# A change to a kernel

A Trainium2 kernel in raw Bass. Each change is traced through the code before it is run; then its result is given, and at the end why.

## The inputs

From the reference program:

~~~python
D_MODEL = 1024
BATCH = 1
SEQ = 256
DEPTH = 1
GRID_W = 64
CTX_LEN = 256
N_BRANCH = 3
BRANCH_WIDTH = D_MODEL // 2
POOL_WINDOWS = (2, 4, 8, 16)
POOL_GROUPS = len(POOL_WINDOWS)
POOL_GROUP_DIM = BRANCH_WIDTH // POOL_GROUPS
DIFF_HEAD_DIM = 64
DIFF_HEADS = BRANCH_WIDTH // (2 * DIFF_HEAD_DIM)
DIFF_V_DIM = 2 * DIFF_HEAD_DIM
DIFF_QK_WIDTH = DIFF_HEADS * 2 * DIFF_HEAD_DIM
DIFF_V_WIDTH = DIFF_HEADS * DIFF_V_DIM
ROPE_AXIS_FREQS = DIFF_HEAD_DIM // 4
ROPE_THETA = 10000.0
Q_BLOCK = 128
RWKV_HEAD = 64
RWKV_HEADS = BRANCH_WIDTH // RWKV_HEAD
RWKV_WIDTH = RWKV_HEADS * RWKV_HEAD
DECAY_LORA = 64
AAA_LORA = 64
GATE_LORA = 128
RWKV_SPLITS = (RWKV_WIDTH, RWKV_WIDTH, RWKV_WIDTH, 2 * DECAY_LORA, 2 * AAA_LORA, GATE_LORA)
RWKV_IN = 3 * RWKV_WIDTH + 2 * DECAY_LORA + 2 * AAA_LORA + GATE_LORA
IN_SPLITS = (BRANCH_WIDTH, DIFF_QK_WIDTH, DIFF_QK_WIDTH, DIFF_V_WIDTH, RWKV_IN, N_BRANCH * D_MODEL)
N_GROUPS = 4
EXPERTS_PER_GROUP = 8
TOP_K = 2
N_MOD = 6
def setup_inputs(seed=0):
    out = dict(first_inputs(seed))
    for name, value in second_inputs(seed + 1).items():
        if name != "x":
            out[name + "_2"] = value
    return out
def setup_inputs(seed=0):
    import zlib
    import numpy as np
    out = dict(_drawn_inputs(seed))
    spreads = {}
    factors = {'norm1_g': 2.801,
     'pool_scale': 2.903,
     'q_norm_g': 6.383,
     'k_norm_g': 5.819,
     'lambda_qk': 8.0,
     'subln_g': 4.424,
     'decay_w2': 4.473,
     'aaa_a2': 3.102,
     'k_k': 3.183,
     'gn_w': 6.814,
     'gn_b': 7.977,
     'mla_q_norm_2': 8.0,
     'mla_kv_norm_2': 8.0,
     'na_rel_bias_2': 28.394,
     'swa_sinks_2': 56.404}
    for name, (base, spread) in spreads.items():
        noise = np.random.default_rng([zlib.crc32(name.encode()), seed]).standard_normal(out[name].shape)
        drawn = base * np.exp(spread * noise) if base else spread * noise
        out[name] = jnp.asarray(drawn.astype(out[name].dtype))
    for name, factor in factors.items():
        out[name] = (out[name] * factor).astype(out[name].dtype)
    return out
~~~

## The kernel

This version passes the check below. Parts that the changes do not touch are left out, as marked.

~~~python
import math
from contextlib import ExitStack
import numpy as np
import concourse.bass as bass
from concourse import mybir
F32 = mybir.dt.float32
U32 = mybir.dt.uint32
I32 = mybir.dt.int32
ALU = mybir.AluOpType
ACT = mybir.ActivationFunctionType
AX = mybir.AxisListType.X
P = 128
# ... lines 13 to 23 left out
CH = 64
NCH = T // CH
NE, NG, EPG = 32, 4, 8
# ... lines 27 to 34 left out
NEG = -1e30
# ... lines 36 to 41 left out
SPARE = ROUTES // (SLOTS + 1)
# ... lines 43 to 63 left out
def constants():
# ... lines 65 to 72 left out
    c["restart"] = np.tile((np.arange(T) % CH != 0).astype(np.float32), (P, 1))
    a, b = (np.arange(P) % 64)[:, None], np.arange(64)[None, :]
    bd = (a // 32 == b // 32)
    stack, diag = [], []
    for d in range(2):
        before = a < b if d == 0 else a > b
        upto = a <= b if d == 0 else a >= b
# ... lines 80 to 86 stand in the diff
    c["tri"] = (i < j).astype(np.float32)
    c["iota"] = np.tile(np.arange(SLOTS, dtype=np.float32), (P, 1))
    q, k = np.arange(SEQ)[:, None], np.arange(SEQ)[None, :]
    far = np.where(np.abs(q - k) <= 128, 0.0, NEG).astype(np.float32)
    seen = np.zeros((P, CTX), np.float32)
    c["swa"] = np.concatenate([seen, far[:P], seen, far[P:]], 1)
    c["number"] = np.arange(P, dtype=np.float32)[:, None]
    cnt = []
    for w in POOL_WINDOWS:
        lo = np.clip(np.arange(SEQ) - w // 2, 0, SEQ - 1)
        hi = np.clip(np.arange(SEQ) + w // 2 - 1, 0, SEQ - 1)
        cnt.append(1.0 / (hi - lo + 1))
    c["cnt"] = np.tile(np.concatenate(cnt).astype(np.float32), (P, 1))
# ... lines 100 to 151 left out
class Side:
    def __init__(self, nc, eng, name, full, back, chain, reads, named):
        self.nc, self.eng, self.name = nc, eng, name
        self.full, self.back, self.chain = full, back, chain
        self.reads, self.named = reads, named
        self.n_back = self.n_chain = self.n_read = 0
        self.own = {}
        self.base, self.it, self.step = {}, None, {}
    def at(self, key, value):
        if self.it is None or key not in self.step:
            return value
        return value + self.it * self.step[key]
    def take(self):
        bank, n = self.reads[self.n_read]
        self.n_read += 1
        self.eng.wait_ge(self.full, self.at("full", n))
        return bank
    def gives(self, ins):
        ins.then_inc(self.back, 1)
        self.n_back += 1
        self.eng.wait_ge(self.back, self.at("back_" + self.name, self.n_back))
    def given(self, ins):
        ins.then_inc(self.back, 1)
        self.n_back += 1
# ... lines 176 to 184 left out
def build(nc, dram, out):
    with ExitStack() as ctx:
# ... lines 187 to 189 left out
        def S(name):
            if name not in sems:
                sems[name] = ctx.enter_context(nc.semaphore(name))
            return sems[name]
# ... lines 194 to 217 left out
        banks = [ctx.enter_context(nc.psum_tensor(f"bank{i}", [P, 512], F32)) for i in range(8)]
        H = Ht[:, :].rearrange("p (k t) -> p k t", k=KD)
        A = At[:, 0:KD * T].rearrange("p (k t) -> p k t", k=KD)
        def C(name):
            o, w = CONST_AT[name]
            return con[:, o:o + w]
# ... lines 224 to 226 left out
        def region(base, cols, pattern=None, **kw):
            v = arena[:, base:base + cols]
            return v.rearrange(pattern, **kw) if pattern else v
        slots_x = [ring[:, i * TILE:(i + 1) * TILE] if i < RING else region(EXTRA + (i - RING) * TILE, TILE)
                   for i in range(BODY)]
        id2 = C("eye64")
        ident, ones, blk = C("ident"), C("ones"), C("blk")
# ... lines 234 to 236 left out
        back = {n: S(f"{n}_gave_back") for n in ("act", "dve")}
# ... lines 238 to 278 left out
        TMP = 22784
        cumt, e1, e2, e3, e4 = (region(TMP + 512 * i, 512) for i in range(5))
        dch = small[:, 0:64].rearrange("p (x c) -> p x c", x=8)
        g_out = A[:, 0:4, 0:CTX]
        SC = {}
        for hh, (stack, power, seed) in enumerate(((15360, 20736, 23808), (16384, 21760, 24064))):
            SC[hh] = dict(
# ... lines 286 to 292 stand in the diff
        UV = [region(22784 + 512 * d, 512, "p (j h n) -> p j h n", j=4, h=2) for d in range(2)]
        wkv = sw[:, 1024:1536].rearrange("p (d j n) -> p d j n", d=2, j=4)
        HALVES = (slice(0, 64), slice(64, 128))
        AHEAD = range(0, NCH // 2 + 1)
        def chunks(step):
            return [step, 3 - step] if step < NCH // 2 else [step, NCH - 1 - (step - 4)]
        def decay_of(step):
            c = chunks(step)
            at = small[:, c[0]:c[0] + 1]
            return bass.AP(at.tensor, at.offset, [at.ap[0], (4 * NCH + c[1] - c[0], 2), (NCH, 4), (0, 64)])
# ... lines 303 to 327 left out
        before, item_row = region(4936, NE), region(4968, SPARE + 1)
# ... lines 329 to 385 left out
        def keys_at(x):
            lo, hi = (512 * (x - 1), 4096 + 512 * (x - 1)) if x else (19456, 19968)
            at = region(lo, 1)
            return [bass.AP(at.tensor, at.offset + CH * z, [at.ap[0], (hi - lo, 2), (2 * CH, NCH // 2), (1, CH)]) for z in range(2)]
        def rate_and_key(x):
            return keys_at(x) if x < 4 else keys_at(x)[::-1]
        def key_pair(x, c):
            lo, hi = (512 * (x - 1), 4096 + 512 * (x - 1)) if x else (19456, 19968)
            return region((lo if c < NCH // 2 else hi) + 2 * CH * (c % (NCH // 2)), 2 * CH)
# ... lines 395 to 402 left out
        def pair(u, base, qk, nk, pv, to, bias=None, sink=None, comb=False, need=()):
            return dict(work(u, base), qk=qk, nk=nk, pv=pv, out=to, bias=bias, sink=sink, comb=comb, need=need)
        HALF = HALVES
        def diff_pairs():
            out = []
            for h in range(4):
                for qt in range(2):
                    qs = slice(qt * P, (qt + 1) * P)
                    out.append(pair(len(out), ATT, [(q_in[r, h, qs], k_in[r, h, :]) for r in HALF], T,
                                    [lambda x, h=h: v_in[:, x, h * P:(h + 1) * P]], w1a[:, h, qs], comb=True))
            return out
        def behind_zeros(part):
            return bass.AP(no_bias.tensor, no_bias.offset, [no_bias.ap[0], (part.offset - no_bias.offset, 2), (1, SEQ)])
        def even_pairs():
# ... lines 417 to 419 left out
            for hp in range(4):
                for i in range(4):
                    nk, qs = T if i >= 2 else CTX, slice(i * P, (i + 1) * P)
                    out.append(pair(len(out), base, [(qf[0:96, h, qs], kf[0:96, h, 0:nk]) for h in (2 * hp, 2 * hp + 1)],
                                    nk, heads(mv, hp), osb[:, hp, qs]))
            for hp in range(4):
                for i in range(4):
                    nk, qs = T if i >= 2 else CTX, slice(i * P, (i + 1) * P)
                    bias = [behind_zeros(nab[:, h, (i - 2) * SEQ:(i - 1) * SEQ]) for h in (2 * hp, 2 * hp + 1)] if i >= 2 else None
                    out.append(pair(len(out), base, [(naq[r, hp, qs], nak[r, hp, 0:nk]) for r in HALF],
# ... lines 430 to 432 left out
        def swa_pairs():
            out = []
            for j in range(8):
                for qt in range(2):
                    qs = slice(qt * P, (qt + 1) * P)
                    band = swa_c[:, qt * T:(qt + 1) * T].rearrange("p (s t) -> p s t", s=2)
                    out.append(pair(len(out), ATT2, [(oq[r, j, qs], okk[r, :]) for r in HALF], T,
# ... lines 440 to 444 left out
        def barrier(side, name, k):
            me = side if isinstance(side, str) else side.name
            eng = {"pe": nc.tensor, "act": nc.scalar, "dve": nc.vector}[me]
            if me != "pe":
                if side.n_back:
                    eng.wait_ge(side.back, side.n_back)
                if side.n_chain:
                    eng.wait_ge(side.chain, side.n_chain)
            eng.nop().then_inc(S(f"{me}_at_phase"), 1)
# ... lines 454 to 457 left out
        def _(pe):
# ... lines 459 to 467 left out
            def job(reader, own=False):
                b = 7 if own else st["rr"] % st["banks"]
                st["rr"] += not own
                if last_user[b] is not None:
                    who, n = last_user[b]
                    pe.wait_ge(st["back"][who], at("back_" + who, n))
                return b, reader
            def done(j, last):
                b, reader = j
                last.then_inc(st["full"], 1)
                st["n"] += 1
                gave[reader] += 1
                last_user[b] = (reader, gave[reader])
                reads[reader].append((banks[b], st["n"]))
# ... lines 482 to 485 left out
            def unit(n=1):
# ... lines 487 to 492 left out
                if o + n == UPT:
                    st["free"].append(st["n"] + 1)
# ... lines 495 to 498 left out
            def mm(o, l, r, start, stop, **kw):
                return nc.tensor.matmul(o, l, r, start=start, stop=stop, **kw)
# ... lines 501 to 630 left out
            def attention(name, pairs, between=lambda u: None):
# ... lines 632 to 634 left out
                for u in range(n + 3):
                    if u < n:
# ... lines 637 to 645 left out
                        scored[name].append(([reads["act"][-2], reads["act"][-1]], gave["act"]))
# ... lines 647 to 675 left out
            def turned_out(m):
# ... lines 677 to 684 left out
                marks.setdefault("turned_out", []).append((banks[j[0]], st["n"]))
            def ffn_down(n, name):
# ... lines 687 to 692 left out
                for m in range(KD // 2):
                    js = [None] * 7
                    for part, ks in enumerate(DOWN):
                        w = unit(UPT)
                        final = part == len(DOWN) - 1
# ... lines 698 to 701 left out
                        for x, (l, r, weights, tokens) in enumerate((
                                (lambda k: a(0, 0, k), x11, 0, 0), (lambda k: a(0, 1, k), x21, 0, 0), (s4, x22, 3, 0),
                                (s2, t2, 1, 2), (s3, t3, 2, 3), (s1, t1, 1, 1), (lambda k: a(1, 1, k), t4, 0, 4))):
                            if part == 0:
# ... lines 706 to 708 left out
                            if tokens and m == 0:
                                pe.wait_ge(S("hidden_summed_" + name), 4 * part + tokens)
# ... lines 711 to 717 left out
                        marks["down_" + name].append(st["n"])
# ... lines 719 to 764 left out
            pe.nop().then_inc(full_x, PER["n"])
# ... lines 766 to 803 left out
            for x in range(8):
# ... lines 805 to 809 left out
                rooted.append(gave["act"])
# ... lines 811 to 816 left out
                last = mm(banks[j[0]][:, 0:SEQ], C("perm64"), src, True, True)
                done(j, last)
                if x >= 4:
# ... lines 820 to 824 left out
                    keys_rooted.append(gave["act"])
# ... lines 826 to 842 left out
            for part, (wname, src) in enumerate((("w2", u_w), ("a2", u_a))):
                for jt in range(4):
# ... lines 845 to 849 left out
                    marks["lora"][part, jt] = gave["act"]
                    second_slab(AT_LORA + 4 * part + jt)
# ... lines 852 to 883 left out
            def quad(o, l, r, start=True, stop=True):
                for hh in range(2):
                    h = slice(64 * hh, 64 * hh + 64)
                    last = mm(o[h], l[h], r[h], start, stop)
                return last
            def ar(d, jt, c):
                x = 4 * d + jt
                return ARL[:, x, c - 4, :] if c >= NCH // 2 else ARC[:, x, c, :]
            def stacks(step):
                two = 128 if step >= NCH // 2 else 64
                for d in range(2):
                    js = [job("dve"), job("dve")]
                    c = chunks(step)[d]
                    for jt in range(4):
                        both = key_pair(4 * d + jt, c)
                        for part in (d, 1 - d):
                            for hh, h in enumerate(HALVES):
                                b = banks[js[hh][0]][:, :].rearrange("p (j n) -> p j n", j=4)
                                ins = mm(b[HALVES[part], jt, 0:two], both[h, CH * part:CH * part + CH],
                                         ar(d, jt, c)[h, 0:two], True, True)
                                if jt == 3 and part == 1 - d:
                                    done(js[hh], ins)
            stacks(0)
            for step in range(NCH):
                lat = step >= NCH // 2
                cs = chunks(step)
                tk = lambda c: slice(c * CH, (c + 1) * CH)
                ready = {}
                for d in range(2):
                    j = job("act")
                    for jt in range(4):
                        last = nc.tensor.transpose(banks[j[0]][:, jt * P:(jt + 1) * P], key_pair(4 * d + jt, cs[d]), ident)
                    done(j, last)
                if step not in AHEAD:
                    stacks(step)
                for hh, h in enumerate(HALVES):
                    j = job("dve")
                    b = banks[j[0]][:, 0:256].rearrange("p (j n) -> p j n", j=4)
                    for jt in range(4):
                        for d in range(2):
                            last = mm(b[HALVES[d], jt, :], ar(d, jt, cs[d])[h, 0:64], key_pair(4 * d + jt, cs[d])[h, CH * d:CH * d + CH], True, True)
                    done(j, last)
                for first in ([cs[1]] if cs[0] == cs[1] + 1 else [cs[0] - 1, cs[1]]):
                    j = job("act")
                    for jt in range(4):
                        last = nc.tensor.transpose(banks[j[0]][:, jt * P:(jt + 1) * P],
                                                   region(17408 + 512 * jt + CH * first, 2 * CH), ident)
                    done(j, last)
                values = gave["act"]
                squared, seeded, keyed, mixed = {}, {}, {}, {}
                for level in range(5):
                    for hh in range(2):
                        w = SC[hh]
                        if level == 0:
                            pe.wait_ge(S("diagonal_in"), 2 * step + hh + 1)
                        else:
                            pe.wait_ge(back["act"], squared[hh])
                        if level == 1:
                            pe.wait_ge(S("seed_in"), 2 * step + hh + 1)
                        elif level > 1:
                            pe.wait_ge(back["dve"], seeded[hh])
                        if level > 0:
                            j = job("dve")
                            b = banks[j[0]][:, 0:256].rearrange("p (j n) -> p j n", j=4)
                            for jt in range(4):
                                last = quad(b[:, jt, :], w["MA"][:, jt, 64:128], w["Pt"][:, jt, :])
                            done(j, last)
                            seeded[hh] = gave["dve"]
                        if level < 4:
                            j = job("act")
                            b = banks[j[0]][:, :].rearrange("p (j n) -> p j n", j=4)
                            for jt in range(4):
                                for d, g in enumerate(HALVES):
                                    mk = w["SK"][g, d, jt, 0:64] if level == 0 else w["MA"][g, jt, 0:64]
                                    ak = w["Ad"][g, jt, :] if level == 0 else w["MA"][g, jt, 64:128]
                                    if level < 3:
                                        mm(b[g, jt, 0:64], ak, mk, True, True)
# ... lines 961 to 966 stand in the diff
                            j = job("act")
                            b = banks[j[0]][:, 0:256].rearrange("p (j n) -> p j n", j=4)
                            for jt in range(4):
                                for d in range(2):
                                    k = HALVES[1 - d]
# ... lines 972 to 1019 stand in the diff
                    for d, jt, hh, h in each:
                        mm(y[h, d, jt, :], ar(d, jt, cs[d])[h, 64:128], wkv[h, d, jt, :], d + jt == 0, False)
                else:
                    stacks(step + 1)
                pe.wait_ge(back["act"], solved[1])
                if step < NCH - 1:
                    j = job("dve")
                    b = by_unit(j)
# ... lines 1028 to 1030 left out
                if lat:
                    for d, jt, hh, h in each:
                        last = mm(y[h, d, jt, :], SC[hh]["SK"][:, d, jt, 64:128], UV[d][:, jt, hh, :], False, d + jt == 4)
# ... lines 1034 to 1039 left out
            for half in range(2):
                j = job("dve")
                b = banks[j[0]][:, :].rearrange("p (j c n) -> p j c n", j=2, c=4)
                for j2 in range(2):
                    for c in range(4):
                        last = quad(b[:, j2, c, :], ysum[:, c, 2 * half + j2, :], id2)
# ... lines 1046 to 1086 left out
            mm(b[:, 0:32], C("tri"), msk[:, 0, :], True, True)
            mm(b[:, 32:64], ones, msk[:, 0, :], True, False)
            mm(b[:, 32:64], C("tri"), msk[:, 1, :], False, True)
# ... lines 1090 to 1137 left out
            mm(b[:, 0:NE], ones[0:NE, :], before[0:NE, :], True, True)
            mm(b[0:NE, 32:33], C("tri")[0:NE, 0:NE], lcol[0:NE, 0:1], True, True)
            mm(b[0:NE, 33:34], C("tri")[0:NE, 0:NE], lcol[0:NE, 1:2], True, True)
# ... lines 1141 to 1173 left out
            mm(b[0:1, 4 * n:5 * n], C("number")[0:NE, :], in_item[0:NE, :], True, True)
# ... lines 1175 to 1189 left out
            for x, who in enumerate(ORDER):
# ... lines 1191 to 1240 left out
            def latent_sums(i):
                if i == 1:
                    pe.wait_ge(back["dve"], marks["proj2"]["dve"] + 5)
                    j = job("dve")
                    last = mm(banks[j[0]][:, 0:SEQ], C("perm32"), krt[:, LAT], True, True)
# ... lines 1246 to 1285 left out
            for g in range(4):
                j = job("dve")
                last = mm(banks[j[0]][64:96, :], C("perm32")[64:96, 64:96], qf[64:96, 2 * g:2 * g + 2, LAT], True, True)
# ... lines 1289 to 1304 left out
            def turned(x):
                pe.wait_ge(back["act"], copied[x])
                j = job("dve")
                last = mm(banks[j[0]][:, 0:SEQ], C("perm64"), okk[:, LAT] if x == 8 else oq[:, x, :], True, True)
                done(j, last)
            for x in range(9):
                project(1, slice(0, T) if x == 8 else LAT, "act", "n5" if x == 0 else None)
                copied.append(gave["act"])
# ... lines 1313 to 1335 left out
        def _(act):
            a = act_s
            f = nc.scalar.activation
            act.nop().then_inc(back_x["act"], PER["act"])
# ... lines 1340 to 1343 left out
            def norm(name, sq, cols, after=None, halves=False, pairs=None):
# ... lines 1345 to 1348 left out
                for k in range(KD):
                    if halves:
                        act.wait_ge(back["dve"], marks[after]["dve"] + k // 2 + 1)
                        a.signals(f(sq[:, k, LAT], H[:, k, LAT], ACT.Square), "squared_" + name)
                        continue
                    if after:
                        act.wait_ge(back["dve"], marks[after]["dve"] + k + 1)
# ... lines 1356 to 1378 left out
            def copies(n, dst, scale=1.0):
                for x in range(n):
                    b = a.take()
                    o = dst(x)
                    a.given(f(o, view(b, o), ACT.Copy, scale=scale))
# ... lines 1384 to 1389 left out
            def attention(name, pairs, between=lambda u: None):
                n = len(pairs)
                for u in range(n + 2):
# ... lines 1393 to 1402 left out
                    if 0 <= u - 2 < n:
                        it = pairs[u - 2]
                        for x in range(len(it["pv"])):
                            b = a.take()
                            a.given(f(it["t"][x][:, 0:it["nk"]], b[:, 0:it["nk"]], ACT.Copy))
# ... lines 1408 to 1412 left out
            def modulation(x):
                if x % KD == KD - 1:
                    b = a.take()
                    a.given(f(rs_t[:, :], b[:, :], ACT.Copy))
            copies(KD, lambda k: H[:, k, :])
            act.wait_ge(back["act"], a.n_back)
# ... lines 1419 to 1430 left out
            for x in range(8):
# ... lines 1432 to 1435 left out
                act.wait_ge(back["act"], a.n_back)
# ... lines 1437 to 1471 left out
            for part, (dst, bias) in enumerate(((LW, "w0"), (AG, "a0"))):
                for jt in range(4):
                    for x in (jt, 4 + jt):
                        if part == 1 and x in (4, 5):
# ... lines 1476 to 1478 left out
                    second_slab(AT_LORA + 4 * part + jt)
            for jt in range(4):
                b = a.take()
                a.given(f(g_out[:, jt, :], b[:, 0:SEQ], ACT.Copy))
# ... lines 1483 to 1496 left out
            for step in range(NCH):
                cs = chunks(step)
                for d in range(2):
                    b = a.take()
                    a.given(f(BK[d], b[:, :].rearrange("p (j n) -> p j n", j=4), ACT.Copy))
                turned_values = lambda: a.take()[:, :].rearrange("p (j h n) -> p j h n", j=4, h=2)
                b = turned_values()
                ins = f(UV[0][HALVES[1]], b[HALVES[1]], ACT.Copy)
                if cs[0] != cs[1] + 1:
                    a.given(ins)
                    b = turned_values()
                a.given(f(UV[1][HALVES[0]], b[HALVES[0]], ACT.Copy))
                for level in range(4):
                    for hh in range(2):
                        b = a.take()[:, :].rearrange("p (j n) -> p j n", j=4)
                        lo = 0 if level < 3 else 64
                        a.given(f(SC[hh]["MA"][:, :, lo:128], b[:, :, lo:128], ACT.Copy))
                    if level == 0:
# ... lines 1515 to 1523 stand in the diff
                    a.given(f(UV[1][HALVES[1], :, hh, :], b[HALVES[1]], ACT.Copy))
                if step in (4, 5):
                    b = a.take()[:, :].rearrange("p (d j n) -> p d j n", d=2, j=4)
                    f(ysum[:, cs[0] - 4, :, :], b[:, 0, :, :], ACT.Copy)
                    a.given(f(ysum[:, cs[1] - 4, :, :], b[:, 1, :, :], ACT.Copy))
            gated(EARLY, 0)
            act.dma_start(xtok2, dram["xin2"]).then_inc(S("x2_in"), 16)
# ... lines 1531 to 1538 left out
            norm("n2", sq_m, LAT, after="res_n2")
            modulate("n2", LAT, mod1[:, 48:64])
            for k2 in range(4):
                b = a.take()
                a.given(f(H[:, 2 * k2:2 * k2 + 2, 0:CTX], b[:, :].rearrange("p (k t) -> p k t", k=2), ACT.Copy))
            f(small[:, LM + 6:LM + 7], eps_c[:, 0:1], ACT.Exp)
            for half in range(2):
                for i in range(2):
                    b = a.take()
                    a.given(f(tok2[:, i, half * 512:(half + 1) * 512], b[:, :], ACT.Copy))
# ... lines 1549 to 1557 left out
            for half in range(2):
                b = a.take()
                a.given(f(hte[:, half * 512:(half + 1) * 512], b[:, :], ACT.Copy))
            b = a.take()
            a.given(f(sgl, b[:, :], ACT.Silu))
            for k in range(0, DENSE, 2):
                b = a.take()
                a.given(f(A[:, k, :], b[:, :], ACT.Copy))
            b = a.take()
            a.given(f(actT, b[:, :], ACT.Copy))
            b = a.take()
            a.given(f(yex[:, 0:512], b[:, :], ACT.Copy))
            b = a.take()
            a.given(f(hte[:, 512:1024], b[:, :], ACT.Copy))
            n_rounds = rounds(act)
            outer = a.n_back
            a.full, a.back, a.n_back = full_x, back_x["act"], PER["act"]
            with nc.scalar.Fori(0, n_rounds) as it:
# ... lines 1576 to 1579 left out
                a.given(f(actT, b[:, :], ACT.Copy))
                b = a.take()
                a.given(f(hte[:, 512:1024], b[:, :], ACT.Copy))
                b = a.take()
                a.given(f(yex[:, 0:512], b[:, :], ACT.Copy))
            a.it = None
            a.full, a.back, a.n_back = full, back["act"], outer
            act.wait_ge(back_x["act"], n_rounds * PER["act"] + PER["act"])
            act.wait_ge(back["act"], a.n_back)
            norm("n3", sq_b, slice(0, T), after="experts_out", halves=True)
# ... lines 1590 to 1600 left out
            for h in range(0, 8, 2):
                b = a.take()
                a.given(f(qf[0:96, h, :], b[0:96, :], ACT.Copy, scale=96 ** -0.5))
            copies(1, lambda j: pair_first[0], 64 ** -0.5)
            for h in range(8):
                b = a.take()
                a.given(f(kf[0:64, h, :], b[0:64, :], ACT.Copy))
            copies(1, lambda j: pair_first[1], 64 ** -0.5)
            copies(1, lambda j: pair_first[0])
            for i in range(4):
                b = a.take()
                a.given(f(mv[:, i, :], b[:, :], ACT.Copy))
# ... lines 1613 to 1617 left out
            norm("n4", sq_b, slice(0, T), after="res_n4")
            modulate("n4", slice(0, T), mod2a[:, 48:64])
            def ffn(n, name):
                q = n // 2
                for m in range(FT):
                    z = fbufs[n][m % 2]
                    b = a.take()
                    a.given(f(z[:, 7, :], b[:, 0:q], ACT.Copy))
# ... lines 1626 to 1637 left out
            norm("n6", sq_b, LAT, after="res_n6")
# ... lines 1639 to 1651 left out
            for i in range(2):
                f(res[:, i, 0:512].rearrange("p (m c) -> p m c", m=2), A[:, 4 * i:4 * i + 2, 0:CTX], ACT.Copy,
# ... lines 1654 to 1659 left out
        def _(dve):
# ... lines 1661 to 1664 left out
            dve.nop().then_inc(back_x["dve"], PER["dve"])
# ... lines 1666 to 1679 left out
            def norm(name, cols, m, part, g=None):
                n = cols.stop - cols.start
                late = name == "n1"
                def coefficients():
                    sc = m[:, 16 * part:16 * part + 16]
# ... lines 1685 to 1694 left out
                if late:
# ... lines 1696 to 1699 left out
                    dve.wait_ge(back["dve"], v.n_back)
# ... lines 1701 to 1706 left out
                for k in range(KD + 1):
# ... lines 1708 to 1719 left out
                    else:
                        dve.wait_ge(back["dve"], v.n_back)
# ... lines 1722 to 1725 left out
                    else:
                        at = 16 * (part - 1) + c
                        ins = ts(z, z, coef[:, c:c + 1], m[:, at:at + 1], MUL, ADD)
                    ins.then_inc(S(("normed_ctx_" if both else "normed_odd_") + name), 1)
            def attention(name, pairs, between=lambda u: None):
                n = len(pairs)
                for u in range(n + 4):
# ... lines 1733 to 1737 left out
                    if u < n:
# ... lines 1739 to 1743 left out
                        for x, (b, count) in enumerate(scored[name][u][0]):
# ... lines 1745 to 1773 left out
                dve.wait_ge(back["dve"], v.n_back)
# ... lines 1775 to 1791 left out
            for g, w in enumerate(POOL_WINDOWS):
# ... lines 1793 to 1844 left out
            for x in range(8):
# ... lines 1846 to 1859 left out
                rotate(lat, C("cos64"), C("sin64"), pads[2][:, 0:SEQ], "rotated")
# ... lines 1861 to 1911 left out
            for x in range(8):
                d, jt = divmod(x, 4)
                lw, ag = LW[:, x, :], AG[:, x, :]
                v.does(V.tensor_tensor_scan(cumt, C("restart"), lw, 0.0, MUL, ADD))
                c3, l3 = (z.rearrange("p (c n) -> p c n", c=NCH) for z in (cumt, e4))
# ... lines 1917 to 1919 left out
                else:
                    v.does(tt(l3, tots[:, x, :].unsqueeze(2).broadcast_to((P, NCH, CH)), c3, SUB))
# ... lines 1922 to 1927 left out
                kk = KK[:, jt, :].rearrange("p (c n) -> p c n", c=NCH)
                ee = e2.rearrange("p (c n) -> p c n", c=NCH)
# ... lines 1930 to 1933 left out
                by_half = lambda z: z.rearrange("p (s c n) -> p s c n", s=2, c=NCH // 2)
                rate, key = rate_and_key(x)
                tt(rate, by_half(ag), by_half(e3), MUL)
                v.does(tt(key, by_half(lw), by_half(e3), MUL))
                early(TAKEN[x], TAKEN[x + 1])
            for jt in range(4):
                v.does(V.tensor_copy(rk_t[:, jt, :], RKs[:, jt, :]))
            barrier(v, "", 1)
            bc = lambda mk: mk.unsqueeze(1).broadcast_to((mk.shape[0], 4, mk.shape[1]))
# ... lines 1943 to 1955 stand in the diff
                return held
            held = stacks(0)
            for step in range(NCH):
# ... lines 1959 to 1979 stand in the diff
                dve.wait_ge(S("seed_in"), 2 * step + 2)
                for level in range(1, 5):
# ... lines 1982 to 1994 stand in the diff
                    b = v.take()[:, :].rearrange("p (d j n) -> p d j n", d=2, j=4)
                    if step:
                        dve.wait_ge(S("state_ready"), step)
                        v.given(tt(wkv, wkv, b, ADD))
                    else:
                        v.given(V.tensor_copy(wkv, b))
                    summed = v.n_back
                if step >= 6:
                    b = v.take()[:, :].rearrange("p (d j n) -> p d j n", d=2, j=4)
                    dve.wait_ge(back["act"], marks["y"])
                    for d in range(2):
                        y = ysum[:, cs[d] - 4, :, :]
# ... lines 2007 to 2036 left out
            def residual(m, part, cols, x=None):
                n = cols.stop - cols.start
                for k in range(KD):
                    b = v.take()
                    if cols.start == 0:
                        c = 16 * part + 2 * k
# ... lines 2043 to 2046 left out
                    else:
                        c = 16 * part + 2 * k
                        v.given(stt(out=H[:, k, LAT], in0=b[:, 0:SEQ], scalar=m[:, c:c + 1], in1=H[:, k, LAT],
                                    op0=MUL, op1=ADD))
                dve.wait_ge(back["dve"], v.n_back)
# ... lines 2052 to 2055 left out
            part = r8[:, 56:120].rearrange("p (i e g) -> p i e g", i=2, e=EPG)
# ... lines 2057 to 2062 left out
            v.does(ts(r8[:, 196:204], C("iota")[:, 0:8], float(SLOTS), None, MUL))
            v.does(tt(ranks.rearrange("p (x c) -> p x c", x=8), C("iota").unsqueeze(1).broadcast_to((P, 8, SLOTS)),
# ... lines 2065 to 2075 left out
            v.does(tt(oh, C("iota")[:, 0:4].unsqueeze(1).broadcast_to((P, 2, 4)),
                      f8[:, :, 0:1].broadcast_to((P, 2, 4)), EQ))
            v.does(tt(part, logit[:, :, 4:36].rearrange("p i (g e) -> p i e g", g=NG),
                      oh.unsqueeze(2).broadcast_to((P, 2, EPG, NG)), MUL))
            v.does(V.tensor_reduce(le8, part, AX, ADD))
# ... lines 2081 to 2087 left out
            v.does(tt(hit, C("iota")[:, 0:NE].unsqueeze(1).broadcast_to((P, 4, NE)),
# ... lines 2089 to 2104 left out
            def chosen(pair, to, weighted):
                for i in range(2):
                    for x in range(2):
                        c = slice(SLOTS * x, SLOTS * (x + 1))
                        at = bass.ds(pair * 2 + x, 1)
                        if weighted:
                            ins = ts(to[:, i, c], C("iota"), picked[:, i, at], weight[:, i, at], EQ, MUL)
                        else:
                            ins = ts(to[:, i, c], C("iota"), picked[:, i, at], None, EQ)
# ... lines 2114 to 2119 left out
            v.signals(ts(before[0:NE, :], C("tri")[0:NE, 0:NE], lcol[0:NE, 0:1], None, MUL), "counted")
# ... lines 2121 to 2134 left out
            v.does(ts(item64, C("iota")[:, 0:SPARE + 1], 1.0, float(SLOTS), ADD, MUL))
# ... lines 2136 to 2139 left out
            row, of_spares = C("iota")[0:1, 0:FIRST + SPARE + 1], lcol[0:1, 5:6]
# ... lines 2141 to 2151 left out
            spots = C("iota")[0:NE, 0:SPARE + 1]
# ... lines 2153 to 2190 left out
            dve.wait_ge(back["dve"], v.n_back)
# ... lines 2192 to 2197 left out
            dve.wait_ge(back["dve"], v.n_back)
            outer = v.n_back
            v.full, v.back, v.n_back = full_x, back_x["dve"], PER["dve"]
# ... lines 2201 to 2223 left out
            v.full, v.back, v.n_back = full, back["dve"], outer
# ... lines 2225 to 2236 left out
            dve.wait_ge(back["dve"], v.n_back)
            def weights_summed(name, m, part):
# ... lines 2239 to 2242 left out
                if part == 0:
# ... lines 2244 to 2277 left out
            rotate(krt[:, LAT], C("cos32"), C("sin32"), rot_t[:, 0:SEQ])
# ... lines 2279 to 2304 left out
            for g in range(4):
                rotate(qf[R32, 2 * g:2 * g + 2, LAT], turn(C("cos32")), turn(C("sin32")),
# ... lines 2307 to 2374 left out
            def ffn(n, name, normed, mod):
# ... lines 2376 to 2388 left out
                for m in range(FT):
# ... lines 2390 to 2395 left out
                    dve.nop().then_inc(S("gate_summed_" + name), 1)
# ... lines 2397 to 2410 left out
            for x in range(9):
                rotate(okk[:, LAT] if x == 8 else oq[:, x, :], C("cos64"), C("sin64"), rtmp, "rotated_odd")
# ... lines 2413 to 2421 left out
            dve.wait_ge(back["dve"], v.n_back)
# ... lines 2423 to 2428 left out
        def _(sp):
# ... lines 2430 to 2451 left out
            def again(i, before, tile):
                sp.wait_ge(full_x, before * PER["n"] + (free_x[i] - PER["n"]))
# ... lines 2454 to 2463 left out
            with nc.sync.Fori(0, n_spare) as it:
                expert = sp.value_load(item_expert[0:1, bass.ds(it, 1)], min_val=0, max_val=NE - 1)
                for i in range(BODY):
                    if i % 2 == 0:
                        again(i, it + HEAD, expert * EXP_TILES + (PRE + i // 2))
                    else:
                        sp.wait_ge(full_x, (it + HEAD) * PER["n"] + (free_x[i] - PER["n"]))
                        sp.nop().then_inc(ring_x[i], 16)
# ... lines 2472 to 2479 left out
def pack(inputs):
# ... lines 2481 to 2495 left out
    mods = np.concatenate([slabs(z) for z in (g["w_ada"][0], g["mod_w_2"][0], g["mod_w_2"][1])])
    mods = mods.reshape(MODS, UPT, P, P)
    rw = np.concatenate([units(w_in[:, 2048:3968]), np.zeros((KD, P, P), np.float32)]).reshape(8, UPT, P, P)
# ... lines 2499 to 2509 left out
    def ffn(l):
# ... lines 2511 to 2515 left out
        for m in range(KD // 2):
            for ks in DOWN:
                tile = np.zeros((2, 2, 4, P, P), np.float32)
                tile[:, :, 0:len(ks)] = dn[2 * m:2 * m + 2, :, ks.start:ks.stop]
                out.append(tile.reshape(UPT, P, P))
        return out
    ev = g["even_w_in_2"][0]
    parts += [units(ev[:, 0:384]), units(np.concatenate([ev[:, 384:416]] * 4, 1)),
              wide(ev[:, 1440:1952]), units(ev[:, 416:1440]), units(g["even_w_out_2"][0])] + ffn(0)
    od = g["odd_w_in_2"][0]
    pair = np.concatenate([np.r_[j * 64:(j + 1) * 64, (j + 8) * 64:(j + 9) * 64] for j in range(8)])
# ... lines 2527 to 2581 left out
~~~

## The check

Each version is built for the chip and then run in the instruction-level simulator with its race detector on. The run must end, and the outputs must be finite and agree with the reference within bounds. A version can fail by a data race, a semaphore race, a deadlock, NaN or inf, wrong values, a read of memory that it has not written, or a refusal by the build. The simulator fills memory that was never written with NaN and refuses most reads of bytes that still belong to an earlier tile.

## Change 1, to the kernel above

~~~diff
--- before.py
+++ after.py
@@ -80,7 +80,7 @@
         after = a > b if d == 0 else a < b
         own = np.arange(P)[:, None] // 64 == d
         stack.append(np.concatenate([np.where(own, before & bd, before), upto], 1))
-        diag.append(np.concatenate([after & bd, after & ~bd], 1))
+        diag.append(np.concatenate([after & bd, before & ~bd], 1))
     c["stack"] = np.concatenate(stack, 1).astype(np.float32)
     c["diag"] = np.concatenate([diag[0][:64], diag[1][64:]]).astype(np.float32)
     c["eye64"] = (a == b).astype(np.float32)
@@ -286,7 +286,7 @@
                 SK=region(stack, 1024, "p (d j n) -> p d j n", d=2, j=4),
                 MA=region(power, 512, "p (j n) -> p j n", j=4),
                 Ad=region(power + 512, 256, "p (j n) -> p j n", j=4),
-                Ao=region(power + 768, 256, "p (j n) -> p j n", j=4),
+                Bo=region(power + 768, 256, "p (j n) -> p j n", j=4),
                 Pt=region(seed, 256, "p (j n) -> p j n", j=4),
                 X=region(20480 if hh == 0 else 24320, 256, "p (j n) -> p j n", j=4))
         BK = [region(at, 512, "p (j n) -> p j n", j=4) for at in (3584, 7680)]
@@ -961,6 +961,16 @@
                                     last = mm(b[g, jt, 64:128], mk, ak, True, True)
                             done(j, last)
                             squared[hh] = gave["act"]
+                    if level == 3 and step:
+                        for hh, h in enumerate(HALVES):
+                            pe.wait_ge(S("state_ready"), step)
+                            pe.wait_ge(back["act"], keyed[hh])
+                            j = job("dve")
+                            b = banks[j[0]][:, 0:256].rearrange("p (j n) -> p j n", j=4)
+                            for jt in range(4):
+                                for d in range(2):
+                                    last = mm(b[HALVES[d], jt, :], ar(d, jt, cs[d])[h, 0:64], wkv[h, d, jt, :], True, True)
+                            done(j, last)
                     if level == 0:
                         pe.wait_ge(back["act"], values)
                         for hh in range(2):
@@ -972,48 +982,36 @@
                                     last = mm(b[HALVES[d], jt, :], SC[hh]["SK"][k, d, jt, 0:64], UV[d][k, jt, hh, :], True, True)
                             done(j, last)
                             keyed[hh] = gave["act"]
-                if step:
-                    for hh, h in enumerate(HALVES):
-                        pe.wait_ge(S("state_ready"), step)
-                        pe.wait_ge(back["act"], keyed[hh])
-                        j = job("dve")
-                        b = banks[j[0]][:, 0:256].rearrange("p (j n) -> p j n", j=4)
-                        for jt in range(4):
-                            for d in range(2):
-                                last = mm(b[HALVES[d], jt, :], ar(d, jt, cs[d])[h, 0:64], wkv[h, d, jt, :], True, True)
-                        done(j, last)
+                by_unit = lambda j: banks[j[0]][:, :].rearrange("p (d j n) -> p d j n", d=2, j=4)
+                by_tile = lambda j: banks[j[0]][:, 0:256].rearrange("p (j n) -> p j n", j=4)
+                near, far, solved = {}, {}, {}
                 for hh in range(2):
                     w = SC[hh]
                     pe.wait_ge(back["dve"], seeded[hh])
-                    j = job("act")
-                    b = banks[j[0]][:, :].rearrange("p (j n) -> p j n", j=4)
+                    pe.wait_ge(back["act"], keyed[hh])
+                    near[hh] = job("act")
                     for jt in range(4):
-                        quad(b[:, jt, 0:64], w["Ao"][:, jt, :], w["Pt"][:, jt, :])
-                        last = quad(b[:, jt, 64:128], w["Pt"][:, jt, :], id2)
-                    done(j, last)
+                        last = quad(by_tile(near[hh])[:, jt, :], w["Pt"][:, jt, :], w["X"][:, jt, :], jt == 0, jt == 3)
+                    done(near[hh], last)
                     mixed[hh] = gave["act"]
                 for hh in range(2):
                     w = SC[hh]
                     pe.wait_ge(back["act"], mixed[hh])
-                    j = job("dve")
-                    b = banks[j[0]][:, 0:256].rearrange("p (j n) -> p j n", j=4)
+                    far[hh] = job("act")
                     for jt in range(4):
-                        last = quad(b[:, jt, :], w["MA"][:, jt, 64:128], w["MA"][:, jt, 0:64])
-                    done(j, last)
-                    seeded[hh] = gave["dve"]
-                solved = {}
+                        last = quad(by_tile(far[hh])[:, jt, :], w["Bo"][:, jt, :], w["MA"][:, jt, 0:64])
+                    done(far[hh], last)
+                    mixed[hh] = gave["act"]
                 for hh in range(2):
                     w = SC[hh]
-                    pe.wait_ge(back["dve"], seeded[hh])
-                    pe.wait_ge(back["act"], keyed[hh])
-                    j = job("act")
-                    b = banks[j[0]][:, 0:256].rearrange("p (j n) -> p j n", j=4)
+                    pe.wait_ge(back["act"], mixed[hh])
                     for jt in range(4):
-                        last = quad(b[:, jt, :], w["Pt"][:, jt, :], w["X"][:, jt, :])
-                    done(j, last)
+                        for g in HALVES:
+                            last = mm(by_tile(near[hh])[g, jt, :], w["Pt"][g, jt, :], w["MA"][g, jt, 64:128], False, True,
+                                      skip_group_check=True)
+                    done(near[hh], last)
                     solved[hh] = gave["act"]
                 each = [(d, jt, hh, h) for d in range(2) for jt in range(4) for hh, h in enumerate(HALVES)]
-                by_unit = lambda j: banks[j[0]][:, :].rearrange("p (d j n) -> p d j n", d=2, j=4)
                 if lat:
                     out = job("act" if step < 6 else "dve")
                     y = by_unit(out)
@@ -1515,9 +1513,10 @@
                         for hh in range(2):
                             b = a.take()[:, 0:256].rearrange("p (j n) -> p j n", j=4)
                             a.given(f(SC[hh]["X"], b, ACT.Copy))
-                for hh in range(2):
-                    b = a.take()[:, :].rearrange("p (j n) -> p j n", j=4)
-                    a.given(f(SC[hh]["MA"], b, ACT.Copy))
+                for part in range(2):
+                    for hh in range(2):
+                        b = a.take()[:, 0:256].rearrange("p (j n) -> p j n", j=4)
+                        a.given(f(SC[hh]["MA"][:, :, 64 * part:64 * part + 64], b, ACT.Copy))
                 for hh in range(2):
                     b = a.take()[:, 0:256].rearrange("p (j n) -> p j n", j=4)
                     f(UV[0][HALVES[0], :, hh, :], b[HALVES[0]], ACT.Copy)
@@ -1943,13 +1942,17 @@
             j4 = lambda b, n=512: b[:, 0:n].rearrange("p (j n) -> p j n", j=4)
             def masked(d, hh, b, lo, hi):
                 return tt(SC[hh]["SK"][:, d, :, lo:hi], j4(b)[:, :, lo:hi], bc(C("stack")[:, d * P + lo:d * P + hi]), MUL)
+            def crossing(d, hh, b):
+                g = HALVES[d]
+                return tt(SC[hh]["Bo"][g], j4(b)[g, :, 0:64], bc(C("diag")[g, 64:128]), MUL)
             def stacks(step):
                 held = []
                 for d in range(2):
                     for hh in range(2):
                         b = v.take()
                         if step in AHEAD:
-                            v.given(masked(d, hh, b, 0, 64 if step < NCH // 2 else 128))
+                            masked(d, hh, b, 0, 64 if step < NCH // 2 else 128)
+                            v.given(crossing(d, hh, b))
                         else:
                             masked(d, hh, b, 0, 64)
                             held.append((d, hh, b))
@@ -1959,21 +1962,22 @@
                 cs = chunks(step)
                 if step not in AHEAD:
                     held = stacks(step)
-                across = []
                 for hh in range(2):
-                    across.append(v.take())
-                    tt(SC[hh]["Ad"], j4(across[hh], 256), bc(C("diag")[:, 0:64]), MUL).then_inc(S("diagonal_in"), 1)
+                    b = v.take()
+                    tt(SC[hh]["Ad"], j4(b, 256), bc(C("diag")[:, 0:64]), MUL).then_inc(S("diagonal_in"), 1)
                 for d, hh, b in held[0:2]:
-                    v.given(masked(d, hh, b, 64, 128))
+                    masked(d, hh, b, 64, 128)
+                    v.given(crossing(d, hh, b))
                 dve.wait_ge(S("diagonal_in"), 2 * step + 2)
                 for hh in range(2):
                     for d, g in enumerate(HALVES):
                         ins = tt(SC[hh]["Pt"][g], SC[hh]["SK"][g, d, :, 0:64], bc(id2[g]), ADD)
                     ins.then_inc(S("seed_in"), 1)
                 for d, hh, b in held[2:4]:
-                    v.given(masked(d, hh, b, 64, 128))
+                    masked(d, hh, b, 64, 128)
+                    v.given(crossing(d, hh, b))
                 for hh in range(2):
-                    v.given(tt(SC[hh]["Ao"], j4(across[hh], 256), bc(C("diag")[:, 64:128]), MUL))
+                    v.given(dve.nop())
                 if step:
                     dve.wait_ge(back["dve"], summed)
                     tt(wkv, wkv, decay_of(step - 1), MUL).then_inc(S("state_ready"), 1)
@@ -1982,13 +1986,10 @@
                     for hh in range(2):
                         b = v.take()
                         v.gives(tt(SC[hh]["Pt"], SC[hh]["Pt"], j4(b, 256), ADD))
-                if step:
-                    for hh in range(2):
-                        b = v.take()
-                        v.given(tt(SC[hh]["X"], SC[hh]["X"], j4(b, 256), ADD))
-                for hh in range(2):
-                    b = v.take()
-                    v.given(tt(SC[hh]["Pt"], SC[hh]["Pt"], j4(b, 256), ADD))
+                    if level == 3 and step:
+                        for hh in range(2):
+                            b = v.take()
+                            v.given(tt(SC[hh]["X"], SC[hh]["X"], j4(b, 256), ADD))
                 if step < NCH // 2:
                     held = stacks(step + 1)
                 if step < NCH - 1:
~~~

### Trace

1. Hunks in order.
 - Constants: `diag` columns 64:128 change from `after & ~bd` to `before & ~bd`.
 - Regions: `Ao` is renamed `Bo` at `power + 768`, same 256 columns.
 - PE: the state product moves inside the level loop at level 3. The tail becomes three stages per hh, `near`, `far` and an accumulation back into `near`.
 - ACT: one 512-column copy into `MA` becomes two 256-column passes.
 - DVE `stacks`: a new `crossing` writes `Bo`, and the give moves onto it.
 - DVE step body: `across` banks are read once, and their give becomes `v.given(dve.nop())`.
 - DVE levels: X is added at level 3, and the last Pt add is removed.

2. Does `Bo` hold the right matrix? The old Ao came from the across product, `ar` as lhsT and the key as rhs, so ar^T·key. The stack bank holds key^T·ar, its transpose. The transpose of an `after` mask is `before`, and `bd` is symmetric. Own keys sit in `HALVES[d]` of a stack bank (`part == d`, `CH * part`), matching `CH * d` in across. `crossing` takes `g = HALVES[d]` and `C("diag")[g, 64:128]`. So Bo = Ao^T.

3. Is the algebra the same? Old: Pt' = Pt + Pt·Ao^T·Pt, U = Pt'^T·X = Pt^T X + Pt^T·Ao·Pt^T X. New: near = Pt^T X, far = Bo^T·near = Ao·near, then near += Pt^T·far. These are equal.

4. PSUM bits for `near`. `quad(..., jt == 0, jt == 3)` issues first_mm for both 64-partition halves at jt 0. This clears the bank's bits in all four quadrants. For jt 1 to 3 the bits are clear, so the writes overwrite and set them. The last stage uses start False on the same 256 columns, so it adds. Had every jt started, the PSUM page of the Trainium skill says the earlier bits would be lost; only jt 0 starts. Far uses start True per jt and accumulates nothing.

5. Does another job take near's bank meanwhile? Between them only far[0] and far[1] call `job`, and consecutive `rr` values give other banks. `done(near[hh])` a second time appends a second read and renews `last_user`. ACT's first read of near is finished because PE waits `mixed[hh]`, now the later far count.

6. ACT take order: PE posts near0, near1, far0, far1, solved0, solved1. ACT takes part 0 hh 0,1 into `MA[:, :, 0:64]`, part 1 hh 0,1 into columns 64:128, then the UV copies. They match. Far reads columns 0:64 after the near copy. The final stage reads 64:128 after the far copy. Level 4 reads `MA[..., 64:128]` before far is issued, and far's full count orders ACT's overwrite.

7. X order: PE at level 3 posts Pt0, Pt1, X0, X1, then level 4 Pt0, Pt1. DVE takes two Pt, then two X, then level 4. `keyed` was set at level 0. Near waits `seeded[hh]` from level 4, a larger count than both X gives, plus `keyed[hh]`. At step 0 neither side has X jobs. PE waits `state_ready` at level 3, and DVE posts that before level 1's takes, so no cycle appears.

8. Bo and SK lifetime. For steps 0 to 4, `held` is empty and Bo is written by `stacks`, step 4's being made at the end of step 3. PE's `stacks(step + 1)` follows far, so overwriting Bo comes after its reads. `masked` loses its own increment, but the crossing behind it in the DVE FIFO carries one. All operands are SBUF or a single PSUM input, with fp32 outputs.

9. The nops. For steps 0 to 4 DVE runs two Ad instructions, `dve.wait_ge(S("diagonal_in"), 2 * step + 2)`, the seed adds, then two nops. The across banks' only reads are finished by that wait, and earlier gives stand ahead of Ad in the FIFO. The counts are orderly there.

10. Step 5 differs: `held` has four entries. With G gives before it, the crossings of held 0 to 3 should bring G+1 to G+4, and the nops G+5 and G+6. All four crossings are issued after the Ad instructions, so the diagonal wait (12) does not cover them. No wait stands between crossings 2 and 3 and the nops. The PSUM page states that a nop runs on the sequencer and is held only for dispatch of earlier instructions, so its increment can fire while they are in flight. Both nops can therefore raise `dve_gave_back` before crossings still queued.

11. Does any wait meet this? PE's `job` waits for the exact count of the bank's last user. Step 5 posts two transposes, four stack banks, two across, then values, squares and keyed. If `st["banks"]` is 7 or 8, a value or square job soon returns to the first stack bank and waits for G+1. A nop can supply that while crossing 0 is still reading the bank. The setting of `st["banks"]` is not printed, but `last_user` waits of this kind are unavoidable with at most eight banks.

12. Can the removed form have had this? Its gives were the Ao `tt` instructions, which complete in FIFO order. Also `barrier` waits for `side.back` and `side.chain` before its nop on ACT and DVE; the new nops have no such wait. Waits for the whole count, such as `v.gives` and `seeded`, remain safe since every increment is needed.

13. Weighing: the algebra, written bits and take orders close. The one fault is the pair of nop increments from step 5 on, sharing a counter with unfinished engine increments. The wait for G+1 can be met by different increments, a semaphore race, and the bank conflict would follow from it. Doubt remains over whether the simulator's DVE treats a nop as ordered behind engine instructions. The forecast is a semaphore race on `dve_gave_back`.

Verdict before the run: it fails with a semaphore race (chance of passing: 42 in 100).

### Result

The version failed with a semaphore race.

~~~text
SemaphoreRace: PE (I-3415) waits for semaphore $104 dve_gave_back >= 141, which can be met by DVE (I-13059) (incremented it to 141) and also by DVE (I-13071) (incremented it to 145), DVE (I-13072) (incremented it to 146): on hardware the wait may pass after either.
~~~

## Trying a fix

Steps 10 and 11 found this: 141 is G+1, the first crossing's give, and the `dve.nop()` gives reach 145 and 146, G+5 and G+6. The nops need a wait for every earlier give; placed before their loop, it keeps the count and `Bo` as they are.

~~~diff
--- before.py
+++ after.py
@@ -1977,4 +1977,5 @@
                     masked(d, hh, b, 64, 128)
                     v.given(crossing(d, hh, b))
+                dve.wait_ge(back["dve"], v.n_back)
                 for hh in range(2):
                     v.given(dve.nop())
~~~

The wait counts every increment issued so far, so both nops come after the four crossings have completed and can no longer supply G+1. Only DVE raises this semaphore, hence the wait needs nothing from PE and adds no cycle. All counts stay as they were. The remaining risk is a second fault hidden behind this one, such as a check on the accumulation back into `near`; the trace's steps 3 to 8 speak against it. Chance of passing: 88 in 100.

The patched version passed the check.

The run confirms that a wait for the earlier gives closes the race, and shows no second fault; it was not run on a chip. The patch cures the fault and keeps the whole change. For steps 0 to 4 the wait adds no order. From step 5 on, the update of `wkv` by `decay_of(step - 1)` is issued only after the crossings have completed. The try's forecast leans on step 5 of the trace, which is partly false.

## Why change 1 failed

The rule comes from the PSUM page of the Trainium skill: a nop runs on the sequencer, which waits only for the dispatch of earlier engine instructions, so its increment signals no completion. Before the change the across banks were given back by the `Ao` `tt`, an engine instruction behind the others in DVE's FIFO.

A chip is exposed: a nop's early increment can release a stack bank that a crossing still reads, inviting a PSUM collision. Ten engine instructions follow the first crossing and the queue holds 8, so the later crossings' banks are likelier victims than the one reported.

The trace in hindsight. The forecast was right, and step 10 decided it, with G at 140. Step 5 is false in "only far[0] and far[1] call `job`": `near[1]` also calls it between `near[0]` and its accumulation, so three jobs intervene there. Its finding about other banks still needs a rotation of more than three. Step 11 rested on the unprinted `st["banks"]`; the message confirms that a PE wait for G+1 exists. The doubt in step 13 about how the simulator treats a nop is settled: it does not order one behind unfinished engine instructions. The algebra of steps 2 to 4 is supported by the patched version, which keeps it and passes.

To carry over. When a bank's give-back moves from an engine instruction to a nop, check two things on each branch of the loop. The reads of that bank must be complete before the nop. For every wait on the same semaphore that the nop could help to meet without being counted, the nop must be ordered after the increments which that wait counts, or after the wait itself.
